# A change to a kernel

A Trainium2 kernel in Tile. Each change is traced through the code before it is run; then its result is given, and at the end why.

## The inputs

From the reference program:

~~~python
D_MODEL = 1024
BATCH = 1
SEQ = 256
DEPTH = 2
N_MIXERS = 4
RMS_EPS = 1e-6
D_FF = ((8 * D_MODEL // 3 + 255) // 256) * 256
DA_HEAD_DIM = 64
DA_HEADS = D_MODEL // (2 * DA_HEAD_DIM)
DA_QBLOCK = 128
RT_HEADS = 4
RT_KEY_DIM = D_MODEL // RT_HEADS
RT_VAL_DIM = 2 * RT_KEY_DIM
RT_CHUNK = 128
SG_WIDTH = 3 * D_MODEL
SG_GROUPS = 8
SG_CHUNK = 128
LRU_WIDTH = ((4 * D_MODEL // 3 + 255) // 256) * 256
LRU_BLOCK = 128
LRU_BLOCKS = LRU_WIDTH // LRU_BLOCK
CONV_WIDTH = 4
RG_C = 8.0
kernel_name = "hybrid_interleaved_macaron_trunk"
~~~

The reference program's inputs, by name, type and shape:

~~~text
x: float32 [1, 256, 1024]
ffn1_norm: float32 [2, 1024]
ffn1_w_in: float32 [2, 1024, 5632]
ffn1_w_out: float32 [2, 2816, 1024]
mix_norm: float32 [2, 1024]
ffn2_norm: float32 [2, 1024]
ffn2_w_in: float32 [2, 1024, 5632]
ffn2_w_out: float32 [2, 2816, 1024]
da_w_in: float32 [1, 1024, 3072]
da_q_gain: float32 [1, 64]
da_k_gain: float32 [1, 64]
da_lambda: float32 [1, 4, 64]
da_subln: float32 [1, 128]
da_w_out: float32 [1, 1024, 1024]
rt_w_in: float32 [1, 1024, 6144]
rt_subln: float32 [1, 4, 512]
rt_w_out: float32 [1, 2048, 1024]
sg_w_in: float32 [0, 1024, 6144]
sg_v_gain: float32 [0, 3072]
sg_w_s: float32 [0, 8, 128, 128]
sg_b_s: float32 [0, 8, 128]
sg_w_out: float32 [0, 3072, 1024]
lr_w_in: float32 [0, 1024, 3072]
lr_conv_w: float32 [0, 4, 1536]
lr_conv_b: float32 [0, 1536]
lr_w_a: float32 [0, 12, 128, 128]
lr_b_a: float32 [0, 1536]
lr_w_x: float32 [0, 12, 128, 128]
lr_b_x: float32 [0, 1536]
lr_lambda: float32 [0, 1536]
lr_w_out: float32 [0, 1536, 1024]
~~~

## The kernel

This version passes the check below.

~~~python
import math
from contextlib import ExitStack, contextmanager
import numpy as np
import concourse.bass as bass
import concourse.tile as tile
from concourse import mybir
from concourse.masks import make_identity
from concourse._compat import with_exitstack
F32 = mybir.dt.float32
F32R = mybir.dt.float32r
AF = mybir.ActivationFunctionType
ALU = mybir.AluOpType
AX = mybir.AxisListType
P = 128
D = 1024
T = 256
NT = T // P
KD = D // P
FF = 2816
EPS = 1e-6
DA_H = 8
DH = 64
RT_H = 4
DV = 512
LAM_INIT = 0.8 - 0.6 * math.exp(0.0)
FAR = 1e30
ROOT_D = 32.0
TAIL = 2
WARM = 24
C_DIST = 0
C_DEC = 384
C_END = C_DEC + RT_H * 384
def constants():
    c = np.zeros((P, C_END), np.float32)
    p = np.arange(P)[:, None]
    k = np.arange(T)[None, :]
    for off, n, q0 in ((0, P, 0), (P, T, P)):
        d = (q0 + p) - k[:, :n]
        c[:, C_DIST + off : C_DIST + off + n] = np.where(d >= 0, d, FAR)
    for h in range(RT_H):
        log_g = math.log(1.0 - 2.0 ** (-5.0 - h))
        d = k - p
        dec = np.where(d >= 0, np.exp(np.maximum(d, 0) * log_g), 0.0) / 16.0
        at = C_DEC + h * 384
        c[:, at : at + T] = dec
        c[:, at + T : at + 384] = dec[:, :P]
    return c
class Flow:
    def __init__(self):
        self.now, self.tasks, self.n = 0.0, [], 0
        self.urgent, self.idle = 0, lambda: None
    def spawn(self, gen):
        task = {"gen": gen, "due": self.now, "done": False, "n": self.n}
        self.n += 1
        self.tasks.append(task)
        self.step(task)
        return task
    def step(self, task):
        try:
            task["due"] = self.now + next(task["gen"])
        except StopIteration:
            task["done"] = True
            self.tasks.remove(task)
    def tick(self, ns):
        self.now += ns
        while due := [t for t in self.tasks if t["due"] <= self.now]:
            self.step(min(due, key=lambda t: (t["due"], t["n"])))
        if not self.urgent:
            self.idle()
    def join(self, *tasks):
        for task in tasks:
            while not task["done"]:
                self.step(task)
class Weights:
    RAW, PARTS, PACE = 3, 4, 1200
    def __init__(self, nc, pool, flow):
        self.nc, self.pool, self.flow = nc, pool, flow
        self.specs, self.raws, self.parts = [], [], []
        self.taken = self.freed = self.next = 0
        self.todo = []
        flow.idle = self.paced
    def add(self, src, shape, pieces):
        self.specs.append((src, shape, pieces))
    def cols(self, w, c0, n, k0=0, nk=KD, pieces=2):
        src = w[k0 * P : (k0 + nk) * P, c0 : c0 + n].rearrange("(k p) c -> p k c", p=P)
        self.add(src, [nk, n], pieces)
    def rows(self, w, k0):
        src = w[k0 * P : (k0 + 2) * P, :].rearrange("(k p) c -> p k c", p=P)
        self.add(src, [2, w.shape[1]], 2)
    def load(self, most=1000):
        while len(self.raws) < min(len(self.specs), len(self.parts) + self.RAW, most):
            i = len(self.raws)
            src, shape, pieces = self.specs[i]
            raw = self.pool.tile([P] + shape, F32, tag="raw", name=f"raw{i}", bufs=self.RAW)
            n = shape[0] // (pieces if pieces > 2 else 1)
            for k in range(0, shape[0], n):
                self.nc.sync.dma_start(raw[:, k : k + n, :], src[:, k : k + n, :])
            self.raws.append(raw)
    def split(self):
        nc = self.nc
        if not self.todo:
            i = len(self.parts)
            if i >= min(len(self.specs), self.freed + self.PARTS):
                return False
            self.load()
            _, shape, pieces = self.specs[i]
            hi = self.pool.tile([P] + shape, F32R, tag="hi", name=f"hi{i}", bufs=self.PARTS)
            lo = self.pool.tile([P] + shape, F32R, tag="lo", name=f"lo{i}", bufs=self.PARTS)
            n = shape[0] // pieces
            self.todo = [(i, slice(k, k + n)) for k in range(0, shape[0], n)]
            self.parts.append((hi, lo))
        i, ks = self.todo.pop(0)
        hi, lo = self.parts[i]
        raw = self.raws[i]
        nc.scalar.copy(hi[:, ks, :], raw[:, ks, :])
        nc.vector.tensor_tensor(lo[:, ks, :], raw[:, ks, :], hi[:, ks, :], ALU.subtract)
        self.next = self.flow.now + self.PACE
        if not self.todo:
            self.raws[i] = None
            self.load()
        return True
    def paced(self):
        if self.flow.now >= self.next:
            self.split()
    def take(self):
        while len(self.parts) <= self.taken or (self.todo and self.todo[0][0] <= self.taken):
            self.split()
        self.taken += 1
        return self.parts[self.taken - 1]
    def free(self, n=1):
        self.freed += n
@contextmanager
def in_order(tc):
    issued = tc.nc.cur_bb.bb.instructions
    start = len(issued)
    yield
    before = {}
    dep = mybir.DependencyInfo(mybir.DependencyClass.NoSync, mybir.DependencyReason.DATA)
    for ins in issued[start:]:
        if ins.engine in before:
            tc.add_manual_dep(ins, before[ins.engine], dep, reason="order")
        before[ins.engine] = ins.name
@with_exitstack
def trunk_kernel(ctx: ExitStack, tc: tile.TileContext, io, out: bass.AP):
    nc = tc.nc
    const = ctx.enter_context(tc.tile_pool(name="const", bufs=1))
    wpool = ctx.enter_context(tc.tile_pool(name="wpool", bufs=4))
    act = ctx.enter_context(tc.tile_pool(name="act", bufs=1))
    blkp = ctx.enter_context(tc.tile_pool(name="blkp", bufs=12))
    work = ctx.enter_context(tc.tile_pool(name="work", bufs=2))
    small = ctx.enter_context(tc.tile_pool(name="small", bufs=4))
    psum = ctx.enter_context(tc.tile_pool(name="psum", bufs=8, space=bass.MemoryType.PSUM))
    flow = Flow()
    wts = Weights(nc, wpool, flow)
    def bank(name):
        return psum.tile([P, 512], F32, tag="ps", name=name)
    def blk(name, dtype, shape):
        return blkp.tile([P] + shape, dtype, tag="blk", name=name)
    h = [act.tile([P, D], F32, tag=f"h{t}", name=f"h{t}") for t in range(NT)]
    def load_x(t):
        for n in range(2):
            ns = slice(n * 512, (n + 1) * 512)
            nc.sync.dma_start(h[t][:, ns], io["x"][0, t * P : (t + 1) * P, ns])
    load_x(0)
    g_row = blk("g_row", F32, [D])[0:1, :]
    nc.sync.dma_start(g_row, io["ffn1_norm"][0:1, :])
    ident = const.tile([P, P], F32, name="ident")
    make_identity(nc, ident)
    half = const.tile([P, 8], F32, name="half")
    nc.vector.memset(half, -0.5)
    ones = const.tile([1, P], F32, name="ones")
    nc.vector.memset(ones, 1.0)
    def plan_ffn(w_in, w_out):
        for j in range(FF // 256):
            pieces = 2 if wts.specs else 4
            wts.cols(w_in, j * 256, 256, pieces=pieces)
            wts.cols(w_in, FF + j * 256, 256, pieces=pieces)
        for c in range(FF // 256):
            wts.rows(w_out, 2 * c)
    def plan_tokens(w, c0):
        for i in range(2):
            wts.cols(w, c0, 512, 4 * i, 4)
    plan_ffn(io["ffn1_w_in"][0], io["ffn1_w_out"][0])
    w = io["da_w_in"][0]
    for c0 in (0, D, 512, D + 512, 2 * D, 2 * D + 512):
        plan_tokens(w, c0)
    for c in range(KD // 2):
        wts.rows(io["da_w_out"][0], 2 * c)
    plan_ffn(io["ffn2_w_in"][0], io["ffn2_w_out"][0])
    plan_ffn(io["ffn1_w_in"][1], io["ffn1_w_out"][1])
    w = io["rt_w_in"][0]
    for hd in range(RT_H):
        plan_tokens(w, 2 * D + hd * DV)
        wts.cols(w, hd * 256, 256)
        wts.cols(w, D + hd * 256, 256)
        plan_tokens(w, 2 * D + RT_H * DV + hd * DV)
    for c in range(RT_H * DV // 256):
        wts.rows(io["rt_w_out"][0], 2 * c)
    plan_ffn(io["ffn2_w_in"][1], io["ffn2_w_out"][1])
    def mm(ps, lhsT, rhs, start, stop):
        nc.tensor.matmul(ps, lhsT=lhsT, rhs=rhs, start=start, stop=stop)
        flow.tick(7 + rhs.free_size() / 2.4 if lhsT.dtype == F32R else 7 + rhs.free_size() / 0.6)
    xn = [None]
    def mm_tokens(ps, t, part, k0, nk, first, last):
        hi, lo = part
        for k in range(nk):
            xh = xn[0][:, k0 + k, t * P : (t + 1) * P]
            xl = xn[0][:, k0 + k, T + t * P : T + (t + 1) * P]
            mm(ps, xh, hi[:, k, :], first and k == 0, False)
            mm(ps, xl, hi[:, k, :], False, False)
            mm(ps, xh, lo[:, k, :], False, last and k == nk - 1)
    def mm_cols(ps, part, c):
        hi, lo = part
        cs = slice(c * P, (c + 1) * P)
        for k in range(KD):
            both = [
                (ps, hi[:, k, cs], xn[0][:, k, :], k == 0, k == KD - 1),
                (ps[:, :T], lo[:, k, cs], xn[0][:, k, :T], False, False),
            ]
            for args in reversed(both) if k == KD - 1 else both:
                mm(*args)
    def transposes(name, src, n):
        pt = bank(name)
        for j in range(n):
            nc.tensor.transpose(pt[:, j * P : (j + 1) * P], src[:, j * P : (j + 1) * P], ident)
        flow.now += 115 * n
        return pt
    def proj_tokens(each, before=(None, None)):
        ws = [wts.take() for _ in range(2)]
        for t in range(NT):
            if before[t] is not None:
                flow.join(before[t])
            ps = bank(f"pj{flow.n}_{t}")
            for i, part in enumerate(ws):
                mm_tokens(ps, t, part, 4 * i, 4, i == 0, i == 1)
                if t == NT - 1:
                    wts.free()
            each(t, ps)
    def split_to(hi, lo, src):
        nc.scalar.copy(hi, src)
        nc.vector.tensor_tensor(lo, src, hi, ALU.subtract)
    def sum_halves(out_ap, ps, name):
        rest = work.tile([P, T], F32, tag="rest", name=f"rest_{name}")
        nc.scalar.copy(rest, ps[:, T:])
        nc.vector.tensor_tensor(out_ap, ps[:, :T], rest, ALU.add)
    def load_gain(src, scale=1.0, n=D, tag="gain"):
        g = work.tile([P, n], F32, tag=tag, name=f"g{flow.n}_{src.tensor.name}", bufs=1)
        nc.sync.dma_start(g, src.partition_broadcast(P))
        if scale != 1.0:
            nc.vector.tensor_scalar_mul(g, g, scale)
        return g
    ssp = {}
    def square_half(t, n, name):
        if n == 0:
            ssp[t] = small.tile([P, 2], F32, tag=f"ssp{t}", name=f"ssp_{name}{t}", bufs=2)
        junk = work.tile([P, 512], mybir.dt.bfloat16, tag="junk", name=f"junk_{name}{t}{n}", bufs=1)
        nc.scalar.activation(
            junk,
            h[t][:, n * 512 : (n + 1) * 512],
            AF.Square,
            scale=1.0 / ROOT_D,
            accum_out=ssp[t][:, n : n + 1],
        )
    def inv_rms(ss_ap, n, name):
        r = small.tile([P, n], F32, tag=f"r{n}", name=f"r_{name}")
        nc.gpsimd.tensor_tensor(r, ss_ap, half[:, :n], ALU.pow)
        return r
    def new_xn(name):
        return act.tile([P, KD, 2 * T], F32R, tag="xn", name=f"xn_{name}")
    def norm_transpose(t, dst, gain, name):
        v = small.tile([P, 1], F32, tag="ssv", name=f"v_{name}{t}")
        nc.vector.tensor_scalar(v, ssp[t][:, 0:1], ssp[t][:, 1:2], EPS, ALU.add, ALU.add)
        r = inv_rms(v, 1, f"{name}{t}")
        xs = []
        for n in range(2):
            x = work.tile([P, 512], F32, tag="xs", name=f"xs_{name}{t}{n}")
            sl = slice(n * 512, (n + 1) * 512)
            nc.vector.scalar_tensor_tensor(x, h[t][:, sl], r, gain[n], ALU.mult, ALU.mult)
            xs.append(x)
        yield 3200
        for n in range(2):
            pt = transposes(f"pt_{name}{t}{n}", xs[n], 4)
            split_to(
                dst[:, n * 4 : n * 4 + 4, t * P : (t + 1) * P],
                dst[:, n * 4 : n * 4 + 4, T + t * P : T + (t + 1) * P],
                pt.rearrange("p (k c) -> p k c", c=P),
            )
            if n == 0:
                yield 600
        if t == NT - 1:
            flow.urgent -= 1
    def out_proj(nk, src, coef, name, gain, last=False):
        nch = nk // 2
        ys = {}
        def chunk_mms(t, n, c, part):
            hi, lo = part
            for k in range(2):
                kk = 2 * c + k
                ah, al = src(kk)
                ah, al = ah[:, t * P : (t + 1) * P], al[:, t * P : (t + 1) * P]
                ns = slice(n * 512, (n + 1) * 512)
                y = ys[t, n]
                mm(y, ah, hi[:, k, ns], kk == 0, False)
                mm(y, al, hi[:, k, ns], False, False)
                mm(y, ah, lo[:, k, ns], False, kk == nk - 1)
        for t in range(NT):
            for n in range(2):
                ys[t, n] = bank(f"y_{name}{t}{n}")
        for c in range(nch - TAIL):
            part = wts.take()
            for t in range(NT):
                for n in range(2):
                    chunk_mms(t, n, c, part)
            wts.free()
        tails = [wts.take() for _ in range(TAIL)]
        tasks = []
        if not last:
            xn[0] = new_xn(name)
        for t in range(NT):
            for n in range(2):
                if not last and (t, n) == (0, 1):
                    flow.urgent += 1
                for i, part in enumerate(tails):
                    chunk_mms(t, n, nch - TAIL + i, part)
                    if (t, n) == (NT - 1, 1):
                        wts.free()
                ns = slice(n * 512, (n + 1) * 512)
                nc.vector.scalar_tensor_tensor(
                    h[t][:, ns], ys[t, n], coef, h[t][:, ns], ALU.mult, ALU.add
                )
                if last:
                    nc.sync.dma_start(out[0, t * P : (t + 1) * P, ns], h[t][:, ns])
                else:
                    square_half(t, n, name)
            if not last:
                tasks.append(flow.spawn(norm_transpose(t, xn[0], [gain[:, :512], gain[:, 512:]], name)))
        return tasks
    def ffn(name, before, next_gain, last=False):
        hT = []
        def gate_tokens(t, ps):
            s = work.tile([P, 256], F32, tag="s", name=f"st_{name}{t}")
            nc.scalar.activation(s, ps[:, :256], AF.Silu)
            g = work.tile([P, 256], F32, tag="hh", name=f"gt_{name}{t}")
            nc.vector.tensor_tensor(g, ps[:, 256:], s, ALU.mult)
            yield 1500
            pt = transposes(f"ptg_{name}{t}", g, 2)
            split_to(
                hT[0][:, :, 0, t * P : (t + 1) * P],
                hT[0][:, :, 1, t * P : (t + 1) * P],
                pt[:, :256].rearrange("p (j c) -> p j c", c=P),
            )
        for j in range(FF // 256):
            hT.append(blk(f"hT_{name}{j}", F32R, [2, 2, T]))
            if j == 0:
                for t in range(NT):
                    flow.join(before[t])
                    if t == 0:
                        wa, wb = wts.take(), wts.take()
                    ps = bank(f"ps0_{name}{t}")
                    mm_tokens(ps[:, :256], t, wa, 0, KD, True, True)
                    if t == NT - 1:
                        wts.free()
                    mm_tokens(ps[:, 256:], t, wb, 0, KD, True, True)
                    if t == NT - 1:
                        wts.free()
                    flow.spawn(gate_tokens(t, ps))
                continue
            wa, wb = wts.take(), wts.take()
            for c in range(2):
                tag = f"{name}{j}_{c}"
                pa = bank(f"pa_{tag}")
                mm_cols(pa, wa, c)
                if c == 1:
                    wts.free()
                a = work.tile([P, T], F32, tag="a", name=f"a_{tag}")
                sum_halves(a, pa, f"a{tag}")
                s = work.tile([P, T], F32, tag="s", name=f"s_{tag}")
                nc.scalar.activation(s, a, AF.Silu)
                pb = bank(f"pb_{tag}")
                mm_cols(pb, wb, c)
                if c == 1:
                    wts.free()
                b = work.tile([P, T], F32, tag="b", name=f"b_{tag}")
                sum_halves(b, pb, f"b{tag}")
                g = work.tile([P, T], F32, tag="hh", name=f"g_{tag}")
                nc.vector.tensor_tensor(g, s, b, ALU.mult)
                split_to(hT[j][:, c, 0, :], hT[j][:, c, 1, :], g)
        return out_proj(
            FF // P,
            lambda k: (hT[k // 2][:, k % 2, 0, :], hT[k // 2][:, k % 2, 1, :]),
            0.5,
            f"{name}o",
            next_gain,
            last,
        )
    def attention(before, next_gain):
        dist = const.tile([P, 384], F32, name="dist")
        nc.sync.dma_start(dist, io["consts"][:, C_DIST : C_DIST + 384])
        gq = const.tile([P, 1], F32, name="gq")
        gk = const.tile([P, 1], F32, name="gk")
        go = const.tile([P, 1], F32, name="go")
        for m in range(2):
            ms = slice(m * DH, (m + 1) * DH)
            nc.sync.dma_start(gq[ms, :], io["da_q_gain"].rearrange("a d -> d a"))
            nc.sync.dma_start(gk[ms, :], io["da_k_gain"].rearrange("a d -> d a"))
        nc.sync.dma_start(go, io["da_subln"].rearrange("a d -> d a"))
        nc.vector.tensor_scalar_mul(gk, gk, math.sqrt(DH))
        nc.vector.tensor_scalar_mul(go, go, math.sqrt(2 * DH) * (1.0 - LAM_INIT))
        lam = const.tile([P, 4, DH], F32, name="lam")
        nc.sync.dma_start(lam, io["da_lambda"][0].partition_broadcast(P))
        lp = const.tile([P, 2, DH], F32, name="lp")
        nc.vector.tensor_tensor(lp, lam[:, 0::2, :], lam[:, 1::2, :], ALU.mult)
        ls = const.tile([P, 2], F32, name="ls")
        nc.vector.tensor_reduce(ls, lp, AX.X, ALU.add)
        le = const.tile([P, 2], F32, name="le")
        nc.scalar.activation(le, ls, AF.Exp)
        nlam = const.tile([P, 1], F32, name="nlam")
        nc.vector.tensor_scalar(nlam, le[:, 1:2], le[:, 0:1], LAM_INIT, ALU.subtract, ALU.subtract)
        def grouped_norm(ps, ng, dim, name):
            sq = work.tile([P, 512], F32, tag="xs", name=f"sq_{name}")
            nc.scalar.activation(sq, ps, AF.Square)
            ss = small.tile([P, ng], F32, tag=f"ss{ng}", name=f"ss_{name}")
            nc.vector.tensor_reduce(ss, sq.rearrange("p (g d) -> p g d", d=dim), AX.X, ALU.add)
            nc.vector.tensor_scalar_add(ss, ss, dim * EPS)
            r = inv_rms(ss, ng, name)
            yield 3500
            qn = work.tile([P, 512], F32, tag="xs", name=f"qn_{name}")
            nc.vector.tensor_tensor(
                qn.rearrange("p (g d) -> p g d", d=dim),
                ps.rearrange("p (g d) -> p g d", d=dim),
                r.unsqueeze(2).broadcast_to([P, ng, dim]),
                ALU.mult,
            )
            yield 2500
            return transposes(f"ptn_{name}", qn, 4).rearrange("p (j c) -> p j c", c=P)
        def heads_norm(t, ps, dst, gcol, name):
            pt = yield from grouped_norm(ps, 8, DH, name)
            nc.scalar.activation(dst[:, :, t * P : (t + 1) * P], pt, AF.Identity, scale=gcol)
        def proj_heads(gcol, name, before=(None, None)):
            dst = blk(f"T_{name}", F32, [4, T])
            tasks = []
            proj_tokens(
                lambda t, ps: tasks.append(
                    flow.spawn(heads_norm(t, ps, dst, gcol, f"{name}{t}"))
                ),
                before,
            )
            return dst, tasks
        sides = (slice(0, P), slice(P, 384))
        def head(g, hh, qT, kT, need, wait, res):
            yield wait
            flow.join(*need)
            slope = 2.0 ** (-8.0 * (g * 4 + hh + 1) / DA_H)
            z = small.tile([P, 4], F32, tag="z", name=f"z_{g}{hh}")
            ps_ = []
            for m in range(2):
                name = f"{g}{hh}{m}"
                ms = slice(m * DH, (m + 1) * DH)
                ps = bank(f"s_{name}")
                nc.tensor.matmul(
                    ps[:, 0:P], lhsT=qT[ms, hh, 0:P], rhs=kT[ms, hh, 0:P], start=True, stop=True
                )
                nc.tensor.matmul(
                    ps[:, P:384], lhsT=qT[ms, hh, P:T], rhs=kT[ms, hh, :], start=True, stop=True
                )
                flow.now += 650
                sb = work.tile([P, 384], F32, tag="sb", name=f"sb_{name}", bufs=2)
                nc.vector.scalar_tensor_tensor(sb, dist, -slope, ps[:, :384], ALU.mult, ALU.add)
                nm = small.tile([P, 2], F32, tag="nm", name=f"nm_{name}")
                p = work.tile([P, 384], F32, tag=f"p{m}", name=f"p_{name}")
                for t, cs in enumerate(sides):
                    nc.vector.tensor_reduce(nm[:, t : t + 1], sb[:, cs], AX.X, ALU.max, negate=True)
                    nc.scalar.activation(
                        p[:, cs],
                        sb[:, cs],
                        AF.Exp,
                        bias=nm[:, t : t + 1],
                        accum_out=z[:, 2 * m + t : 2 * m + t + 1],
                    )
                ps_.append(p)
            yield 3000
            rz = small.tile([P, 4], F32, tag="rz", name=f"rz_{g}{hh}")
            nc.vector.reciprocal(rz, z)
            nc.vector.tensor_scalar(rz[:, 2:4], rz[:, 2:4], nlam, None, ALU.mult)
            a = work.tile([P, 384], F32, tag="att", name=f"att_{g}{hh}")
            for t, cs in enumerate(sides):
                nc.vector.tensor_scalar(
                    ps_[1][:, cs], ps_[1][:, cs], rz[:, 2 + t : 3 + t], None, ALU.mult
                )
                nc.vector.scalar_tensor_tensor(
                    a[:, cs], ps_[0][:, cs], rz[:, t : t + 1], ps_[1][:, cs], ALU.mult, ALU.add
                )
            yield 3000
            pt = transposes(f"pa_{g}{hh}", a, 3)
            aT = work.tile([P, 384], F32, tag="aT", name=f"aT_{g}{hh}", bufs=4)
            nc.scalar.copy(aT, pt[:, :384])
            res[g, hh] = aT
        aTs, oT = {}, {}
        def values(g, v, need, outs):
            po = [bank(f"po_{g}{t}") for t in range(NT)]
            for hh in range(4):
                flow.join(need[hh])
                if hh == 0:
                    yield 800
                aT = aTs[g, hh]
                hs = slice(hh * P, (hh + 1) * P)
                for t, cs, vt, first, last in (
                    (0, slice(0, P), 0, True, True),
                    (1, slice(P, T), 0, True, False),
                    (1, slice(T, 384), 1, False, True),
                ):
                    nc.tensor.matmul(
                        po[t][:, hs], lhsT=aT[:, cs], rhs=v[:, vt, hs], start=first, stop=last
                    )
                flow.now += 670
                yield 0
            norms = [flow.spawn(values_norm(g, t, po[t], outs)) for t in range(NT)]
            yield 0
            flow.join(*norms)
        def values_norm(g, t, po, outs):
            pt = yield from grouped_norm(po, 4, 2 * DH, f"o{g}{t}")
            for i in range(2):
                hi = outs[i][:, :, 0, t * P : (t + 1) * P]
                lo = outs[i][:, :, 1, t * P : (t + 1) * P]
                s = pt[:, 2 * i : 2 * i + 2, :]
                nc.scalar.activation(hi, s, AF.Identity, scale=go)
                nc.vector.scalar_tensor_tensor(lo, s, go, hi, ALU.mult, ALU.subtract)
        heads = {}
        for g in range(2):
            qT, tq = proj_heads(gq, f"q{g}", before if g == 0 else (None, None))
            kT, tk = proj_heads(gk, f"k{g}")
            heads[g] = [
                flow.spawn(head(g, hh, qT, kT, tq + tk, 6500 + 4500 * hh, aTs)) for hh in range(4)
            ]
        tv = []
        for g in range(2):
            v = blk(f"v_{g}", F32, [NT, 512])
            proj_tokens(lambda t, ps, v=v: nc.scalar.copy(v[:, t, :], ps))
            oT[g] = [blk(f"oT_{g}{i}", F32R, [2, 2, T]) for i in range(2)]
            tv.append(flow.spawn(values(g, v, heads[g], oT[g])))
        def src(k):
            flow.join(tv[k // 4])
            pair = oT[k // 4][k // 2 % 2]
            return pair[:, k % 2, 0, :], pair[:, k % 2, 1, :]
        return out_proj(KD, src, 1.0, "dao", next_gain)
    def retention(before, next_gain):
        mT, done = [], []
        def mix(hd, v, qk, sg, sub, dec, pair):
            yield 1500
            sT = bank(f"sT_{hd}")
            for cs, ks, qs in (
                (slice(0, T), slice(0, P), slice(0, T)),
                (slice(T, 384), slice(P, T), slice(P, T)),
            ):
                for dk in range(2):
                    nc.tensor.matmul(
                        sT[:, cs],
                        lhsT=qk[:, 2 + dk, ks],
                        rhs=qk[:, dk, qs],
                        start=dk == 0,
                        stop=dk == 1,
                    )
            flow.now += 1300
            pT = work.tile([P, 384], F32, tag="att", name=f"pT_{hd}")
            nc.vector.tensor_tensor(pT, sT[:, :384], dec, ALU.mult)
            yield 2500
            po = [bank(f"rpo_{hd}{t}") for t in range(NT)]
            nc.tensor.matmul(po[0], lhsT=pT[:, 0:P], rhs=v[:, 0, :], start=True, stop=True)
            nc.tensor.matmul(po[1], lhsT=pT[:, P:T], rhs=v[:, 0, :], start=True, stop=False)
            nc.tensor.matmul(po[1], lhsT=pT[:, T:384], rhs=v[:, 1, :], start=False, stop=True)
            flow.now += 2600
            rs = []
            for t in range(NT):
                junk = work.tile([P, 512], mybir.dt.bfloat16, tag="junk", name=f"rj_{hd}{t}", bufs=1)
                ss = small.tile([P, 1], F32, tag="ssr", name=f"ssr_{hd}{t}")
                nc.scalar.activation(junk, po[t], AF.Square, accum_out=ss)
                nc.vector.tensor_scalar_add(ss, ss, DV * EPS)
                rs.append(inv_rms(ss, 1, f"rt{hd}{t}"))
            yield from gated(hd, po, rs, sg, pair)
        def gated(hd, po, rs, sg, pair):
            while len(gates[hd]) < NT:
                yield 1000
            ms = []
            for t in range(NT):
                m = work.tile([P, 512], F32, tag="xs", name=f"m_{hd}{t}")
                nc.vector.scalar_tensor_tensor(m, po[t], rs[t], sg[:, t, :], ALU.mult, ALU.mult)
                ms.append(m)
            yield 4000
            for t in range(NT):
                pt = transposes(f"ptm_{hd}{t}", ms[t], 4).rearrange("p (j c) -> p j c", c=P)
                for i in range(2):
                    split_to(
                        pair[i][:, :, 0, t * P : (t + 1) * P],
                        pair[i][:, :, 1, t * P : (t + 1) * P],
                        pt[:, 2 * i : 2 * i + 2, :],
                    )
                yield 0
        gates = {}
        for hd in range(RT_H):
            dec = work.tile([P, 384], F32, tag="dec", name=f"dec_{hd}", bufs=1)
            nc.sync.dma_start(dec, io["consts"][:, C_DEC + hd * 384 : C_DEC + (hd + 1) * 384])
            sub = load_gain(io["rt_subln"][0, hd], math.sqrt(DV), DV, "sub")
            v = blk(f"rv_{hd}", F32, [NT, DV])
            proj_tokens(
                lambda t, ps: nc.scalar.copy(v[:, t, :], ps), before if hd == 0 else (None, None)
            )
            qk = blk(f"rqk_{hd}", F32, [4, T])
            for i in range(2):
                part = wts.take()
                for c in range(2):
                    ps = bank(f"pqk_{hd}{i}{c}")
                    mm_cols(ps, part, c)
                    if c == 1:
                        wts.free()
                    sum_halves(qk[:, 2 * i + c, :], ps, f"qk{hd}{i}{c}")
            sg = blk(f"sg_{hd}", F32, [NT, DV])
            pair = [blk(f"mT_{hd}{i}", F32R, [2, 2, T]) for i in range(2)]
            mT += pair
            gates[hd] = []
            done.append(flow.spawn(mix(hd, v, qk, sg, sub, dec, pair)))
            def gate(t, ps):
                nc.scalar.activation(sg[:, t, :], ps, AF.Silu)
                nc.vector.tensor_tensor(sg[:, t, :], sg[:, t, :], sub, ALU.mult)
                gates[hd].append(t)
            proj_tokens(gate)
        def src(k):
            flow.join(done[k // 4])
            return mT[k // 2][:, k % 2, 0, :], mT[k // 2][:, k % 2, 1, :]
        return out_proj(RT_H * DV // P, src, 1.0, "rto", next_gain)
    wts.load(1)
    load_x(1)
    wts.load()
    warm = bank("warm")
    for _ in range(WARM):
        nc.tensor.transpose(warm[:, :P], ident, ident)
    g0 = [bank(f"g0{n}") for n in range(2)]
    for n in range(2):
        nc.tensor.matmul(
            g0[n], lhsT=ones, rhs=g_row[:, n * 512 : (n + 1) * 512], start=True, stop=True
        )
    xn[0] = new_xn("in")
    flow.urgent += 1
    ready = []
    with in_order(tc):
        for t in range(NT):
            for n in range(2):
                square_half(t, n, "in")
            ready.append(flow.spawn(norm_transpose(t, xn[0], g0, "in")))
            for _ in range(2):
                wts.split()
            if t == 0:
                flow.join(ready[0])
                for _ in range(2):
                    wts.split()
    ready = ffn("f0", ready, load_gain(io["mix_norm"][0]))
    ready = attention(ready, load_gain(io["ffn2_norm"][0]))
    ready = ffn("f1", ready, load_gain(io["ffn1_norm"][1]))
    ready = ffn("f2", ready, load_gain(io["mix_norm"][1]))
    ready = retention(ready, load_gain(io["ffn2_norm"][1]))
    ffn("f3", ready, None, last=True)
    assert wts.freed == len(wts.specs) and not flow.tasks
_INS = [
    "x", "ffn1_norm", "ffn1_w_in", "ffn1_w_out", "mix_norm", "ffn2_norm", "ffn2_w_in", "ffn2_w_out",
    "da_w_in", "da_q_gain", "da_k_gain", "da_lambda", "da_subln", "da_w_out",
    "rt_w_in", "rt_subln", "rt_w_out",
]
def kernel(**inputs):
    import concourse.bacc as _bacc
    from concourse.bass_utils import run_bass_kernel_spmd as _run
    nc = _bacc.Bacc("TRN2", target_bir_lowering=False, num_devices=1)
    arrays, io = {}, {}
    given = {n: np.ascontiguousarray(inputs[n]) for n in _INS} | {"consts": constants()}
    for name, a in given.items():
        arrays[f"in_{name}_dram"] = a
        io[name] = nc.dram_tensor(
            f"in_{name}_dram", a.shape, mybir.dt.from_np(a.dtype), kind="ExternalInput"
        ).ap()
    out = nc.dram_tensor("out_0_dram", (1, T, D), F32, kind="ExternalOutput").ap()
    with tile.TileContext(nc) as tc:
        trunk_kernel(tc, io, out)
    r = _run(nc, [arrays], core_ids=[0])
    return r.results[0]["out_0_dram"]
~~~

## The check

Each version is built for the chip and then run in the instruction-level simulator with its race detector on. The run must end, and the outputs must be finite and agree with the reference within bounds. A version can fail by a data race, a semaphore race, a deadlock, NaN or inf, wrong values, a read of memory that it has not written, or a refusal by the build. The simulator fills memory that was never written with NaN and refuses most reads of bytes that still belong to an earlier tile. Tile gives a tile its slot at its first write; tiles of one tag take their slots in the order in which the code first writes them, while other ready work may be reordered; a deadlock over slots is found when the kernel is built.

## Change 1, to the kernel above

~~~diff
--- before.py
+++ after.py
@@ -492,9 +492,9 @@
                 )
             yield 3000
             pt = transposes(f"pa_{g}{hh}", a, 3)
-            aT = work.tile([P, 384], F32, tag="aT", name=f"aT_{g}{hh}", bufs=4)
-            nc.scalar.copy(aT, pt[:, :384])
-            res[g, hh] = aT
+            if hh % 2 == 0:
+                res[g, hh // 2] = blk(f"aT_{g}{hh}", F32, [2, 384])
+            nc.scalar.copy(res[g, hh // 2][:, hh % 2, :], pt[:, :384])
         aTs, oT = {}, {}
         def values(g, v, need, outs):
             po = [bank(f"po_{g}{t}") for t in range(NT)]
@@ -502,7 +502,7 @@
                 flow.join(need[hh])
                 if hh == 0:
                     yield 800
-                aT = aTs[g, hh]
+                aT = aTs[g, hh // 2][:, hh % 2, :]
                 hs = slice(hh * P, (hh + 1) * P)
                 for t, cs, vt, first, last in (
                     (0, slice(0, P), 0, True, True),
@@ -641,7 +641,7 @@
     xn[0] = new_xn("in")
     flow.urgent += 1
     ready = []
-    with in_order(tc):
+    if True:
         for t in range(NT):
             for n in range(2):
                 square_half(t, n, "in")
@@ -677,6 +677,7 @@
         ).ap()
     out = nc.dram_tensor("out_0_dram", (1, T, D), F32, kind="ExternalOutput").ap()
     with tile.TileContext(nc) as tc:
-        trunk_kernel(tc, io, out)
+        with in_order(tc):
+            trunk_kernel(tc, io, out)
     r = _run(nc, [arrays], core_ids=[0])
     return r.results[0]["out_0_dram"]
~~~

### Trace

1. Hunks in order.
 - Hunk 1, in `head`: the tile `aT` of tag "aT" (`work`, 4 slots of 1536 bytes) goes. Each pair of heads shares a `blk` tile `[2, 384]` of tag "blk" (12 slots), keyed `res[g, hh // 2]`; each head copies into half `hh % 2`.
 - Hunk 2, in `values`: `aT` becomes the slice `aTs[g, hh // 2][:, hh % 2, :]`.
 - Hunk 3: `with in_order(tc):` around the first norm becomes `if True:`.
 - Hunk 4: the whole `trunk_kernel` call runs inside `in_order(tc)`, so each engine's instructions are chained by NoSync edges in trace order.

2. Space. "blk" tiles are 4096 bytes at most (`[2, 2, T]`, `[4, T]`, `[NT, 512]`, `[D]`), and the new one is 2·384·4 = 3072. The slot size stays 4096, and tag "aT" returns 6144 bytes per partition. No overflow.

3. Keys. Can head 1 reach `res[g, 0]` before head 0 creates it? Waits are `6500 + 4500 * hh`, with two `yield 3000` behind them. `tick` steps the smallest due time, ties by `n`. Head 0 starts earlier and each of its later due times is set earlier, so it reaches its third step first even when `flow.now` has jumped. `values` joins `need[0]`, then `need[1]`, and so on. Nothing in `head` calls `tick`, so no nested stepping occurs. For g=0: head 0 creates (0,0), head 1 fills half 1, head 2 creates (0,1), head 3 fills half 1; g=1 uses separate keys. Closed by `if hh % 2 == 0:` together with the due order.

4. Shapes and bytes. `nc.scalar.copy` takes `pt[:, :384]` into a `[P, 384]` slice, PSUM to SBUF on ScalarE, which is allowed. The matmul's `lhsT=aT[:, cs]` slices an AP again, as `ah[:, t * P : (t + 1) * P]` does. Head hh writes exactly the 384 columns that `values` reads for hh, after `flow.join(need[hh])`. No unwritten byte is read. Writing half 1 while PE reads half 0 touches different bytes.

5. "blk" slots in attention. The tiles are qT0, kT0, aT(0,0), aT(0,1), qT1, kT1, v0, two oT0, two aT for g=1, v1, two oT1: 14 for 12 slots. Are all 14 ever live together? Heads of g=0 start by about 20000 units after their spawn, and q1 and k1 projections take four rounds of 24 matmuls at 220, about 21 µs. So the last reads of qT0 and kT0 are traced about when v0's projection starts. That leaves at most 12 for all the rest. aT(0,·) and v0 also end with `values(0)`, whose spawn follows v0's projection. The eleven f0 `hT` tiles are read by an `out_proj` traced before any attention write, and `g_row` dies at the g0 matmuls. After attention, `hT` of f1 is first written after every oT read is traced. No tile waits for a slot whose release is traced later.

6. Retention on the same tag: eight mT tiles accumulate, plus rv, qk and sg of the current head. At hd=3 that is 8+3 = 11. rv3's first write comes 5.3 µs after the gates of head 2, when qk2, rv2 and sg2 are read or about to be (`yield 1000`, then `m`). Even counting an overlapping sg2, 6 + 1 + 1 stays below 12.

7. The global chain. Trace order respects data dependencies, so a cycle needs a first write that waits on a slot whose holder's last access is traced later. Suspicion: some tag leaned on reordering. Tag "xs" (2 slots): `norm_transpose` writes two and reads them after 3200 and 600; t=1's spawn follows 24 matmuls, 5284, so t=0 is done. In the first norm `flow.join(ready[0])` separates the two. `heads_norm`: sq is read at once, qn lives 2500; rounds are 5284 apart, so one qn plus one sq. `values_norm`: two tasks are spawned, but `flow.join(*norms)` finishes the first before the second's qn. Retention: two m tiles live 4000, heads over 20 µs apart. Closed.

8. PSUM, 8 banks. In attention's `out_proj`, four y banks, two po banks of `values(1)` and one for a transpose or score make 7. In retention: two po, one sT or transpose, one or two projection banks. In the first norm: warm, two g0, one transpose. The eight suffice in trace order.

9. Weights. raw i+3 is loaded after `split` has traced the last read of raw i (`if not self.todo: ... self.load()`), with 3 slots. hi/lo i needs `i < self.freed + self.PARTS`, and `wts.free()` always follows the last matmul of its part. Serial order fits.

10. Single-slot tags. `gain`: both `scalar_tensor_tensor` reads run at spawn in `out_proj`, before the next `load_gain` is called. `dec` is read 1500 after the spawn, inside the gate projection of 10.5 µs; `sub` is read by `gate` before the next head's load. `xn`: projections precede the next `new_xn` writes. "junk" has no reader. "p0", "p1" and "att" hold two, with heads 4500 apart and lifetimes of 3000; even a late first head leaves two live.

11. Does removing the inner `in_order` lose anything? The outer one covers the same instructions and more, in the same trace order. Instruction lists come from one block, as the code has no runtime loop.

12. NoSync edges beside real hazards. Consecutive VectorE pairs such as `nc.vector.reciprocal(rz, z)` and the `tensor_scalar` on `rz[:, 2:4]` need a semaphore: the Trainium skill's VectorE page says the DRAIN does not make a same-engine read-after-write safe. The added edge only records an order; Tile derives the data wait from its own access tracking. Whether a manual edge could displace a tracked one between the same two instructions is in code left out, so no fault is concluded. `before` is keyed by engine and always points backwards, so edges cannot form a cycle among themselves.

13. Weighing. The riskiest access is the shared tile under the 12-slot tag with every engine fixed in trace order; qT0 and kT0 being dead before the late writes closes it, and the other tags also fit serially. The remaining doubt is the builder's handling of NoSync edges over the whole kernel, which no printed line turns into a failure. The forecast is a pass.

Verdict before the run: it passes the check (chance of passing: 71 in 100).

### Result

The version passed the check.

## Why change 1 passed

A near version deadlocked:

~~~text
DeadlockException: Deadlock detected!
Tile aT_10_2581 (needed by I-2582, InstTensorCopy from kernel.py::496) is waiting for a slot of tag 'aT' of pool 'work' (bufs=4); all of that tag's slots are held by aT_00_2247, aT_01_2318, aT_02_2374, aT_03_2415.
Tile raw49_2722 (needed by I-2723, InstDMACopy from kernel.py::97) is waiting for a slot of tag 'raw' of pool 'wpool' (bufs=3); all of that tag's slots are held by raw46_2433, raw47_2466, raw48_2573.
If the tiles on a line above must be live at the same time, raise bufs= for their tag or give some of them another tag.
  line 679, in kernel: with tile.TileContext(nc) as tc:
~~~

From that version to this one:

~~~diff
--- before.py
+++ after.py
@@ -493,7 +493,7 @@
             yield 3000
             pt = transposes(f"pa_{g}{hh}", a, 3)
-            aT = work.tile([P, 384], F32, tag="aT", name=f"aT_{g}{hh}", bufs=4)
-            nc.scalar.copy(aT, pt[:, :384])
-            res[g, hh] = aT
+            if hh % 2 == 0:
+                res[g, hh // 2] = blk(f"aT_{g}{hh}", F32, [2, 384])
+            nc.scalar.copy(res[g, hh // 2][:, hh % 2, :], pt[:, :384])
         aTs, oT = {}, {}
         def values(g, v, need, outs):
@@ -503,5 +503,5 @@
                 if hh == 0:
                     yield 800
-                aT = aTs[g, hh]
+                aT = aTs[g, hh // 2][:, hh % 2, :]
                 hs = slice(hh * P, (hh + 1) * P)
                 for t, cs, vt, first, last in (
~~~

The weak point is the first write of the second group's weights, `aT_10`. Under `with in_order(tc):` around `trunk_kernel`, ScalarE runs in trace order, so a copy that needs a slot must not wait for a reader that depends on later ScalarE work.

The near version kept four "aT" slots. Its message says that `aT_10_2581` waits while aT_00 to aT_03 hold them. Their readers, the matmuls of `values(0)`, are traced later. They also need `v[:, t, :]`, written by `nc.scalar.copy(v[:, t, :], ps)`. The likely link is that the t = 1 copy is traced behind `aT_10`'s copy on ScalarE; the message does not name that pair. The raw49 line likely follows from the same stall.

`res[g, hh // 2] = blk(f"aT_{g}{hh}", F32, [2, 384])` removes the wait. When `aT_10` is written, at most qT0, kT0, two aT, qT1, kT1, v0 and it are live: 8 of 12 slots. Over the attention block 14 such tiles exist, but qT0 and kT0 are read out before the last ones are written.

The kernel first shown held four slots safely because ScalarE was not chained outside the first norm, so other ready work could go first. The rule comes from the code and the message.

The trace in hindsight. Step 5 decided it, by the rule that step 7 states: a cycle needs a slot whose holder's last access is traced later. Its count holds: 14 tiles, less qT0 and kT0, makes 12.

Step 3, "so no nested stepping occurs", does not follow from the absence of `tick`: `flow.join(*need)` in `head` steps any `heads_norm` task that is not yet done. Those are not heads, so the key order stands.

Step 7, "24 matmuls, 5284", is false: 24 × (7 + 512 / 2.4) = 5288. Two such rounds make step 10's gate projection 10.6 µs, not 10.5. The margins are unaffected.

Step 12 rested on left-out builder code; the pass settles that the chained edges build and run clean in the simulator, and nothing about the chip (not run). No step noticed that four "aT" slots would have failed under the global order.

To carry over. When a whole Tile kernel is pinned to trace order per engine, check for each tag whether a new tile's first write is traced before the last access of the tile whose slot it needs, and whether that access waits for that write, by data or through the pinned order of any engine.
